# A change to a kernel

A Trainium2 kernel in Tile. Each change is traced through the code before it is run; then its result is given, and at the end why.

## The inputs

From the reference program:

~~~python
D_MODEL = 1024
BATCH = 1
SEQ = 512
DEPTH = 1
D_CONV = D_MODEL // 2
CONV_W = 3
D_RWKV = D_MODEL // 2
HEAD_SIZE = 64
N_HEADS = D_RWKV // HEAD_SIZE
DECAY_LORA = 64
ICLR_LORA = 64
GATE_LORA = 128
GN_EPS = 64e-5
D_FF = 2816
RMS_EPS = 1e-6
COLS_A = 3 * D_CONV
COLS_B = 3 * D_RWKV + DECAY_LORA + ICLR_LORA + GATE_LORA
COLS_G = 2 * D_MODEL
COLS_IN = COLS_A + COLS_B + COLS_G
SPLIT_B = [D_RWKV, 2 * D_RWKV, 3 * D_RWKV, 3 * D_RWKV + DECAY_LORA, 3 * D_RWKV + DECAY_LORA + ICLR_LORA]
_first_inputs = first_inputs
_narrow_inputs = first_inputs
DEPTH_2 = 2
GRID_W = 64
MIX_WIDTH = 2 * D_MODEL
FOURIER_WIDTH = MIX_WIDTH // 2
N_FOURIER_GROUPS = 4
FOURIER_GROUP = FOURIER_WIDTH // N_FOURIER_GROUPS
ATTN_WIDTH = MIX_WIDTH - FOURIER_WIDTH
HEAD_DIM = 128
N_Q_HEADS = ATTN_WIDTH // HEAD_DIM
N_KV_HEADS = 2
Q_PER_KV = N_Q_HEADS // N_KV_HEADS
KV_WIDTH = N_KV_HEADS * HEAD_DIM
Q_BLOCK = 128
ROPE_THETA = 10000.0
ROPE_AXIS_DIM = HEAD_DIM // 2
N_RNN_BLOCKS = 16
def setup_inputs(seed=0):
    out = dict(first_inputs(seed))
    for name, value in second_inputs(seed + 1).items():
        if name != "x":
            out[name + "_2"] = value
    return out
def setup_inputs(seed=0):
    import zlib
    import numpy as np
    out = dict(_drawn_inputs(seed))
    spreads = {}
    factors = {'even_norm_2': 8.0,
     'even_w_in_2': 5.885,
     'fourier_w_2': 5.977,
     'q_gain_2': 8.0,
     'k_gain_2': 8.0,
     'even_w_out_2': 5.898,
     'odd_norm_2': 64.0,
     'odd_w_in_2': 26.776,
     'conv_w_2': 27.6,
     'conv_b_2': 64.0,
     'gate_a_w_2': 64.0,
     'gate_a_b_2': 64.0,
     'gate_x_w_2': 60.144,
     'gate_x_b_2': 64.0,
     'rglru_lambda_2': 64.0,
     'odd_w_out_2': 26.592,
     'final_norm_2': 8.091}
    for name, (base, spread) in spreads.items():
        noise = np.random.default_rng([zlib.crc32(name.encode()), seed]).standard_normal(out[name].shape)
        drawn = base * np.exp(spread * noise) if base else spread * noise
        out[name] = __import__('jax').numpy.asarray(drawn.astype(out[name].dtype))
    for name, factor in factors.items():
        out[name] = (out[name] * factor).astype(out[name].dtype)
    return out
~~~

## The kernel

This version passes the check below. Parts that the changes do not touch are left out, as marked.

~~~python
import heapq
import numpy as np
import concourse.bass as bass
import concourse.tile as tile
from concourse import mybir
F32 = mybir.dt.float32
F32R = mybir.dt.float32r
AF = mybir.ActivationFunctionType
ALU = mybir.AluOpType
AX = mybir.AxisListType
PSUM = bass.MemoryType.PSUM
S = 512
D = 1024
_PI = 128 * 128 + 128
def _mats(t, tp):
    return bass.AP(tensor=t.tensor, offset=t.offset + 4 * tp * _PI, ap=[[128, 128], [_PI, 4], [1, 128]])
def _diag(t, r0, nr):
    return bass.AP(tensor=t.tensor, offset=t.offset + r0 * 128, ap=[[32 * 128 + 32, 32], [128, nr], [1, 32]])
KT = 8
KAPPA = -0.6065306597126334
_VECS = [
    ("ffn1_norm", 8), ("mix_norm", 8), ("ffn2_norm", 8), ("final_norm", 8),
# ... lines 23 to 28 left out
_VOFF = {}
_NV = 0
for _n, _c in _VECS:
    _VOFF[_n] = _NV
    _NV += _c
def _vec_cols(a):
    return np.ascontiguousarray(a).reshape(-1, 128).T
def _groups(w, kt, nc):
    k, n = w.shape
    return np.ascontiguousarray(
        w.reshape(kt, 128, n // nc, nc).transpose(2, 1, 0, 3))
def _down_groups(w, k0, nk, nc=128):
    return _groups(np.ascontiguousarray(w[k0 * 128:(k0 + nk) * 128]), nk, nc)
_CST = ["ident", "ones", "bones", "mS", "mI", "mST", "m32"]
_COFF = {n: i * 128 for i, n in enumerate(_CST)}
_COFF["i64"] = len(_CST) * 128
_COFF["e32"] = _COFF["i64"] + 64
_COFF["eps"] = _COFF["e32"] + 256
_COFF["reset"] = _COFF["eps"] + 4
_NC = _COFF["reset"] + 512
def _const_block():
    c = np.zeros((128, _NC), np.float64)
    p = np.arange(128)[:, None]
    q = np.arange(128)[None, :]
    same = (p // 64) == (q // 64)
    m = {
        "ident": p == q,
        "ones": np.ones((128, 128)),
        "bones": same,
        "mS": same & (p < q),
        "mI": same & (p <= q),
        "mST": same & (q < p),
    }
    for b in (32,):
        m[f"m{b}"] = (p // (2 * b) == q // (2 * b)) & (p % (2 * b) < b) & (q % (2 * b) >= b)
    for n in _CST:
        c[:, _COFF[n]:_COFF[n] + 128] = m[n]
    c[:, _COFF["i64"]:_COFF["i64"] + 64] = (p % 64) == np.arange(64)[None, :]
    c[:, _COFF["e32"]:_COFF["e32"] + 256] = np.repeat(np.eye(32).reshape(4, 256), 32, 0)
    c[:, _COFF["eps"]] = 1e-6
    c[:, _COFF["eps"] + 1] = 64e-5
    c[:, _COFF["eps"] + 3] = 1.0
    c[:, _COFF["reset"]:_COFF["reset"] + 512] = (np.arange(512) % 64 != 0)[None, :]
    return c.astype(np.float32)
def _rope_block():
    t = np.arange(512)
    row = (t // 64).astype(np.float32)
    col = (t % 64).astype(np.float32)
    inv = (np.float32(10000.0) ** (-np.arange(0, 64, 2, dtype=np.float32) / np.float32(64))).astype(np.float32)
    ar = (row[:, None] * inv[None]).astype(np.float32).astype(np.float64)
    ac = (col[:, None] * inv[None]).astype(np.float32).astype(np.float64)
    c = np.concatenate([np.cos(ar), np.cos(ar), np.cos(ac), np.cos(ac)], 1)
    s = np.concatenate([-np.sin(ar), np.sin(ar), -np.sin(ac), np.sin(ac)], 1)
    o = np.stack([c, s]).reshape(2, 4, 128, 128).transpose(2, 0, 1, 3)
    return np.ascontiguousarray(o).astype(np.float32)
def _dft1_block():
    c = np.arange(256)
    j = np.arange(256)
    ang = 2 * np.pi * ((c[:, None] * np.where(j < 129, j, j - 128)[None]) % 256) / 256
    t = np.where((j < 129)[None], np.cos(ang), np.sin(ang))
    return np.ascontiguousarray(t.reshape(2, 128, 256).transpose(1, 0, 2)).astype(np.float32)
def _dft2_block():
    s = np.arange(256)
    j = np.arange(256)
    sc = 1.0 / np.sqrt(512.0 * 256.0)
    out = np.zeros((2, 2, 256, 256))
    for e in range(2):
        ang = 2 * np.pi * ((s[:, None] * (2 * j + e)[None]) % 512) / 512
        out[0, e] = np.cos(ang) * sc
        out[1, e] = np.sin(ang) * sc
    out = out.reshape(2, 2, 2, 128, 256).transpose(3, 0, 1, 2, 4)
    return np.ascontiguousarray(out).astype(np.float32)
def layout(i):
    f = lambda n: np.asarray(i[n], dtype=np.float32)
    o = {}
    o["xT"] = np.ascontiguousarray(f("x")[0].T).reshape(8, 128, 512).transpose(1, 0, 2).copy()
    o["vec"] = np.ascontiguousarray(np.concatenate([_vec_cols(f(n)) for n, _ in _VECS], 1))
    o["cst"] = _const_block()
# ... lines 107 to 146 left out
def _mask(ap):
    t = ap.tensor
    dims = list(ap.ap)
    ps, pn = dims[0]
    n = 1
    for s in list(t.shape)[1:]:
# ... lines 153 to 158 left out
    for st, cnt in dims[1:]:
        if cnt == 1 or st == 0:
            continue
        if abs(st) == 1 and g > 1:
            lo = min(0, st * (cnt - 1))
            new = set()
# ... lines 165 to 172 left out
    for q in pos:
        m |= 1 << (q // g)
    return t.name, p0, p0 + int(pn), m
_TABLES = {"exp": ("Exp", "Tanh"), "sig": ("Sigmoid", "Tanh"), "sqrt": ("Sqrt",), "silu": ("Silu", "Tanh")}
_FUNCS = {"Exp", "Tanh", "Sigmoid", "Sqrt", "Silu"}
class Rec:
# ... lines 179 to 191 left out
    def tile(self, ap, tag, slots, whole=False):
        self.tag[ap.tensor.name] = (tag, whole)
        self.size[tag] = slots
        return ap
    def add(self, eng, fn, args, kw, alts=()):
# ... lines 197 to 236 left out
        return o
    def copy(self, out, in_, engs=("scalar", "vector")):
        f = {"scalar": "copy", "vector": "tensor_copy"}
        a = [(e, f[e], (out, in_), {}) for e in engs]
        return self.add(*a[0], alts=a[1:])
    def tt(self, out, a, b, op, engs=("vector", "gpsimd")):
        l = [(e, "tensor_tensor", (out, a, b, op), {}) for e in engs]
        return self.add(*l[0], alts=l[1:])
    def schedule(self, hold=2000.0):
        ops = self.ops
        n = len(ops)
        first, uses = {}, {}
# ... lines 249 to 261 left out
        use = {t: np.zeros(n + 1, np.int32) for t in self.size}
# ... lines 263 to 275 left out
        at = {e: 0.0 for e in engs}
# ... lines 277 to 288 left out
        def room(o):
            if o.seq > front + self.ahead.get(o.fn, self.ahead[None]):
                return False
            for nm in o.touch:
                if nm in first and nm not in held:
                    t = self.tag[nm][0]
                    if free[t] <= 0:
                        return False
                    f = first[nm]
                    if f > front and use[t][front:f].max() >= self.size[t]:
                        return False
            return True
# ... lines 301 to 313 left out
        while len(order) < n or ends:
# ... lines 315 to 328 left out
            for e in engs:
# ... lines 330 to 338 left out
                while ready[e]:
# ... lines 340 to 350 left out
                    if o.table is not None and table is not None and o.table not in _TABLES[table]:
                        wait = False
                        for f in _TABLES[table]:
                            l = tabs.get(f, ())
                            while l and l[0].eng is not None:
                                l.pop(0)
                            wait = wait or (l and l[0].seq < o.seq)
                        if wait and now - o.ready[e] < hold:
                            keep.append(it)
                            poll = min(poll, o.ready[e] + hold)
# ... lines 361 to 434 left out
    def emit(self, tc):
        prev = None
        after = mybir.DependencyInfo(mybir.DependencyClass.NoSync, mybir.DependencyReason.DATA)
        for o in self.order:
            o.ins = getattr(getattr(self.nc, o.eng), o.fn)(*o.args, **o.kw)
            if prev is not None:
                tc.add_manual_dep(o.ins.ins, prev.ins.ins.name, after, reason="order of issue")
            prev = o
class _Eng:
    def __init__(self, rec, name):
        self._r, self._n = rec, name
    def __getattr__(self, fn):
        return lambda *a, **k: self._r.add(self._n, fn, a, k)
def _elems(ap):
    n = 1
    for s in list(ap.shape)[1:]:
        n *= int(s)
    return n
def _run(ap):
    n = 1
    for st, cnt in reversed(list(ap.ap)[1:]):
        if st != n and cnt > 1:
            break
        n *= cnt
    return 4 * n
_LAT = {
# ... lines 461 to 499 left out
class Net:
    def __init__(self, tc, a, ctx, wbufs=(3, 4, 4), slots=76):
        self.tc, self.a = tc, a
        self.nc = self.rec = Rec(tc.nc)
        self.cp = ctx.enter_context(tc.tile_pool(name="cst", bufs=1))
        self.wp = ctx.enter_context(tc.tile_pool(name="wgt", bufs=1))
        self.wbufs = dict(zip(("raw", "wh", "wl"), wbufs))
        self.tp = ctx.enter_context(tc.tile_pool(name="act", bufs=1))
        self.sp = ctx.enter_context(tc.tile_pool(name="small", bufs=4))
        self.pm = ctx.enter_context(tc.tile_pool(name="pmm", bufs=8, space=PSUM))
        self.dp = ctx.enter_context(tc.tile_pool(name="dram", bufs=1, space=bass.MemoryType.DRAM))
# ... lines 511 to 514 left out
        self.cst = self.cp.tile([128, _NC], F32, name="cst")
        self.vec = self.cp.tile([128, _NV], F32, name="vec")
# ... lines 517 to 519 left out
        self.ident = self.c("ident")
        self.cr = {}
        for m in ("ones", "bones"):
            self.cr[m] = self.cp.tile([128, 128], F32R, name="r" + m)
# ... lines 524 to 526 left out
        self.one = self.cst[:, _COFF["eps"] + 3:_COFF["eps"] + 4]
    def c(self, n, w=128):
        return self.cst[:, _COFF[n]:_COFF[n] + w]
    def v(self, n, i=0):
        o = _VOFF[n] + i
        return self.vec[:, o:o + 1]
    def nm(self, p):
        self.n += 1
        return f"{p}{self.n}"
    def T(self, dt=F32, shape=(128, 512), p="t"):
        return self.rec.tile(self.tp.tile(list(shape), dt, tag="t", name=self.nm(p), bufs=self.slots),
                             "t", self.slots)
    def sm(self, n, tag=None, bufs=None):
        tag, bufs = tag or f"s{n}", bufs or 8
        return self.rec.tile(self.sp.tile([128, n], F32, tag=tag, name=self.nm("s"), bufs=bufs), tag, bufs)
    def P(self, shape=(128, 512)):
        return self.rec.tile(self.pm.tile(list(shape), F32, tag="m", name=self.nm("pm")), "m", 8, True)
    def W(self, shape=(128, 512)):
        return self.rec.tile(self.pm.tile(list(shape), F32, tag="m", name=self.nm("pw")), "m", 8, True)
    def wt(self, shape, dt, tag):
        n = self.wbufs[tag]
        return self.rec.tile(self.wp.tile(list(shape), dt, tag=tag, name=self.nm(tag), bufs=n), tag, n)
    def run(self):
        self.rec.schedule()
        self.rec.emit(self.tc)
    def D(self, p):
        t = self.rec.tile(self.dp.tile([8, _PI], F32, name=self.nm(p)), "dram", 99, True)
        return t
    def load_x(self, ap, after=None):
        self.x = [self.T(p="x") for _ in range(KT)]
        for k in range(KT):
            o = self.nc.sync.dma_start(out=self.x[k], in_=ap[:, k])
            if after is not None:
                o.deps.append(after)
    def store_x(self):
        t = self.dp.tile([128, 8, 512], F32, name=self.nm("xd"))
        for k in range(KT):
            self.nc.sync.dma_start(out=t[:, k], in_=self.x[k])
        return t
    def wload(self, ap, shape):
        nc = self.nc
        raw = self.wt(shape, F32, "raw")
        nc.sync.dma_start(out=raw, in_=ap)
        h = self.wt(shape, F32R, "wh")
        l = self.wt(shape, F32R, "wl")
        nc.copy(h, raw)
        nc.vector.tensor_tensor(l, raw, h.bitcast(F32), ALU.subtract)
        return h, l
    def group(self, name, g):
        ap = self.a[name]
        return self.wload(ap[g], ap.shape[1:])
    def group_tm(self, g):
        return [self.wload(self.a["e_qkv"][g][:, i], (128, 4, 256)) for i in range(2)]
    def mm3(self, out, wh, wl, xh, xl, start, stop):
        nc = self.nc
        nc.tensor.matmul(out, wh, xh, start=start, stop=False)
        nc.tensor.matmul(out, wh, xl, start=False, stop=False)
        nc.tensor.matmul(out, wl, xh, start=False, stop=stop)
    def gemm(self, out, w, xs, m=0, start=True, stop=True):
        h, l = w
        n = len(xs)
        for k, (xh, xl) in enumerate(xs):
            self.mm3(out, h[:, k, m * 128:(m + 1) * 128], l[:, k, m * 128:(m + 1) * 128], xh, xl,
                     start and k == 0, stop and k == n - 1)
    def split(self, src, dt_shape=(128, 512)):
        h = self.T(F32R, dt_shape, "h")
        l = self.T(F32R, dt_shape, "l")
        self.nc.copy(h, src)
        self.nc.vector.tensor_tensor(l, src, h.bitcast(F32), ALU.subtract)
        return h, l
    def split_scaled(self, src, g):
        h = self.T(F32R, p="xh")
        l = self.T(F32R, p="xl")
        self.nc.scalar.activation(h, src, AF.Copy, scale=g)
        self.nc.vector.scalar_tensor_tensor(l, src, g, h.bitcast(F32), op0=ALU.mult, op1=ALU.subtract)
        return h, l
# ... lines 603 to 619 left out
    def fold(self, ps, m, t):
        nc = self.nc
        h, l = self.split(t)
        nc.tensor.matmul(ps, self.cr[m], h, start=True, stop=False)
        nc.tensor.matmul(ps, self.cr[m], l, start=False, stop=True)
    def rsqrt(self, out, ps, scale, eps):
        nc = self.nc
        r = self.T(p="rt", shape=out.shape)
        nc.scalar.activation(r, ps, AF.Sqrt, bias=self.eps6, scale=scale)
        nc.vector.reciprocal(out, r)
        nc.scalar.activation(r, out, AF.Square)
        nc.vector.scalar_tensor_tensor(r, ps, eps / scale, r, op0=ALU.add, op1=ALU.mult)
        nc.vector.tensor_scalar(r, r, -0.5 * scale, 1.5, op0=ALU.mult, op1=ALU.add)
        nc.vector.tensor_tensor(out, out, r, ALU.mult)
    def rms(self, gname):
        xs = [self.split_scaled(self.x[k], self.v(gname, k)) for k in range(KT)]
        self.rec.bias = self.late
        ps = self.sumsq()
        rstd = self.T(p="rstd")
        self.rsqrt(rstd, ps, 1.0 / D, 1e-6)
        self.rec.bias = 0
        return xs, rstd
# ... lines 642 to 645 left out
        for ch, nk in enumerate((8, 8, 6)):
# ... lines 647 to 668 left out
    def mixer(self):
        nc, tc = self.nc, self.tc
        self._mixer()
    def _w_in(self, t):
        ps = self.P()
        self.gemm(ps, self.group("w_in", t), self.xs)
        return ps
    def _shifted(self, t, ps):
        nc = self.nc
        i = t - 12
        p = self.T()
        nc.vector.tensor_tensor(p, ps, self.rstd, ALU.mult)
        o = self.T(p="sh")
        nc.scalar.activation(o, p, AF.Copy, scale=self.omu[:, i:i + 1])
        nc.vector.scalar_tensor_tensor(o[:, 1:512], p[:, 0:511], self.v("mu_b", i), o[:, 1:512],
                                       op0=ALU.mult, op1=ALU.add)
        return o
    def _mixer(self):
        nc = self.nc
        V, G, A, PE = nc.vector, nc.gpsimd, nc.scalar, nc.tensor
        self.xs, self.rstd = self.rms("mix_norm")
        xd = self.store_x()
        self.omu = self.sp.tile([128, 14], F32, tag="omu", name="omu", bufs=1)
        V.tensor_scalar(self.omu, self.vec[:, _VOFF["mu_b"]:_VOFF["mu_b"] + 14], -1.0, 1.0, op0=ALU.mult, op1=ALU.add)
        self.oka = self.sp.tile([128, 4], F32, tag="oka", name="oka", bufs=1)
# ... lines 694 to 727 left out
        def gate(t):
            s = self.T(p="gt")
            V.tensor_tensor(s, self._w_in(t), self.rstd, ALU.mult)
            A.activation(s, s, AF.Sigmoid)
            return s
        def out_a(h):
            w = self.group("w_out_a", h)
            for m in range(2):
                ps = self.P()
                self.gemm(ps, w, ya, m)
                s = gate(26 + 2 * h + m)
                V.tensor_tensor(s, s, ps, ALU.mult)
                ga.append(s)
        def pair(j):
            rkv = [self._shifted(t, self._w_in(t)) for t in (12 + j, 16 + j, 20 + j)]
            return self.pair(j, *rkv)
        def gates(a, b):
            gb.extend(gate(34 + i) for i in range(a, b))
# ... lines 746 to 749 left out
        p1 = pair(1)
# ... lines 751 to 753 left out
        p2 = pair(2)
# ... lines 755 to 757 left out
        p3 = pair(3)
# ... lines 759 to 779 left out
    def pair(self, j, rF, kF, vF):
        nc = self.nc
        V, G, A, PE = nc.vector, nc.gpsimd, nc.scalar, nc.tensor
        v = self.v
        ch = lambda t: t.rearrange("p (c i) -> p c i", c=8)
        lwh, lwl = self.lw
        cols = slice(j * 128, j * 128 + 128)
        pw = self.P()
        self.mm3(pw, lwh[0:64, 0, cols], lwl[0:64, 0, cols], self.tw[0][0:64], self.tw[1][0:64], True, True)
        sw = self.T()
        A.activation(sw, pw, AF.Sigmoid, bias=v("w0", j))
# ... lines 791 to 793 left out
        A.activation(ic, pa, AF.Sigmoid, bias=v("a0", j))
        pg = self.P()
        self.mm3(pg, lwh[:, 1, cols], lwl[:, 1, cols], self.sg[0], self.sg[1], True, True)
        gF = self.T(p="g")
        A.copy(gF, pg)
        cs = self.T()
        V.tensor_tensor_scan(cs, self.cst[:, _COFF["reset"]:_COFF["reset"] + 512], sw, 0.0, op0=ALU.mult, op1=ALU.add)
        csm = self.T()
        V.tensor_tensor(ch(csm), ch(cs), ch(cs)[:, :, 31:32].to_broadcast([128, 8, 64]), ALU.subtract)
        F = self.sm(8)
        V.tensor_copy(F[:, 7:8], csm[:, 511:512])
        V.tensor_tensor(F[:, 0:7].unsqueeze(2), ch(csm)[:, 0:7, 63:64], ch(cs)[:, 1:8, 31:32], ALU.add)
        G.tensor_tensor(sw, csm, sw, ALU.subtract)
        A.activation(sw, sw, AF.Exp, scale=KAPPA)
        eR = self.T()
        A.activation(eR, csm, AF.Exp, scale=KAPPA)
        A.activation(csm, csm, AF.Exp, scale=-KAPPA)
        eB = csm
        A.activation(F, F, AF.Exp, scale=KAPPA)
        q = self.T()
        A.activation(q, kF, AF.Square, scale=v("k_k", j))
        ss = self.P()
        self.fold(ss, "bones", q)
        V.tensor_scalar(q, ss, 1e-24, None, op0=ALU.max)
        A.activation(q, q, AF.Sqrt)
# ... lines 819 to 821 left out
        AR = [self.T(shape=(128, 2, 2, 128), p="ar") for _ in range(2)]
        BK = [self.T(shape=(128, 2, 2, 128), p="bk") for _ in range(2)]
        tv = lambda t, h: t[:, 256 * h:256 * h + 256].rearrange("p (a i) -> p a i", a=2)
        for h in range(2):
            V.scalar_tensor_tensor(AR[h][:, :, 0], tv(rn, h), -1.0, tv(sw, h), op0=ALU.mult, op1=ALU.mult)
            G.tensor_tensor(AR[h][:, :, 1], tv(rF, h), tv(eR, h), ALU.mult)
        V.tensor_tensor(rn, rn, ic, ALU.mult)
        for h in range(2):
            V.tensor_tensor(BK[h][:, :, 0], tv(rn, h), tv(eB, h), ALU.mult)
        V.tensor_scalar(ic, ic, v("k_a", j), self.oka[:, j:j + 1], op0=ALU.mult, op1=ALU.add)
        G.tensor_tensor(kF, kF, ic, ALU.mult)
        for h in range(2):
            G.tensor_tensor(BK[h][:, :, 1], tv(kF, h), tv(eB, h), ALU.mult)
        V.scalar_tensor_tensor(rF, rF, v("r_k", j), kF, op0=ALU.mult, op1=ALU.mult)
        pb = self.P()
        self.fold(pb, "bones", rF)
        bon = self.T(p="bon")
        V.tensor_tensor(bon, vF, pb, ALU.mult)
        ab = [self.chunk_ab(AR[tp], BK[tp]) for tp in range(2)]
        TTs = self.inverse32(ab, j)
        return j, AR, BK, F, vF, ab, TTs, bon, gF
    def pair_out(self, j, AR, BK, F, vF, ab, TTs, bon, gF):
        nc = self.nc
        V, G, A, PE = nc.vector, nc.gpsimd, nc.scalar, nc.tensor
        v = self.v
        ch = lambda t: t.rearrange("p (c i) -> p c i", c=8)
        BH = [self.T(p="bh"), self.T(p="kh")]
        for i in range(2):
            for h in range(2):
                G.tensor_tensor(BH[i][:, 256 * h:256 * h + 256].rearrange("p (a c i) -> p a c i", a=2, c=2),
                                BK[h][:, :, i].rearrange("p a (c i) -> p a c i", c=2),
                                F[:, 4 * h:4 * h + 4].rearrange("p (a c) -> p a c", a=2).unsqueeze(3)
                                .to_broadcast([128, 2, 2, 64]), ALU.mult)
        dF = self.T(p="dF")
        G.tensor_tensor(ch(dF), self.c("i64", 64).unsqueeze(1).to_broadcast([128, 8, 64]),
                        F.unsqueeze(2).to_broadcast([128, 8, 64]), ALU.mult)
        pv = self.W((128, 4, 128))
        for t in range(4):
            PE.transpose(pv[:, t], vF[:, t * 128:(t + 1) * 128], self.ident)
        vT = self.T(shape=(128, 4, 128), p="vT")
        A.copy(vT, pv)
        zb = [self.T(shape=(128, 4, 128), p="zb") for _ in range(2)]
        for z in zb:
            G.memset(z, 0.0)
        zc = lambda c: zb[c // 4][:, c % 4]
        st = []
        for tp in range(2):
            st.append(self.batch(AR[tp], BK[tp], BH, dF, vT, tp, ab[tp], TTs[tp]))
        for tp in range(2):
            MT, N, _, _ = st[tp]
            for c in range(4):
                cc = 4 * tp + c
                if cc == 7:
                    break
                if cc == 0:
                    for hh in range(2):
                        r = slice(hh * 64, hh * 64 + 64)
                        A.copy(zc(1)[r, r], N[r, 0])
                    continue
                pz = self.W((128, 64))
                for hh in range(2):
                    r = slice(hh * 64, hh * 64 + 64)
                    PE.matmul(pz[r], MT[r, c], zc(cc)[r, r], start=True, stop=True)
                for hh in range(2):
                    r = slice(hh * 64, hh * 64 + 64)
                    V.tensor_tensor(zc(cc + 1)[r, r], pz[r], N[r, c], ALU.add)
        py = self.W((128, 4, 128))
        for tp in range(2):
            _, _, QG, Rh = st[tp]
            for tt in range(2):
                t = 2 * tp + tt
                for c in range(2):
                    r = slice(c * 64, c * 64 + 64)
                    last = t == 0 and c == 0
                    for hh in range(2):
                        PE.matmul(py[r, t, hh * 64:hh * 64 + 64], QG[hh][:, tt, c * 64:c * 64 + 64],
                                  vT[:, t, hh * 64:hh * 64 + 64], start=hh == 0, stop=last and hh == 1)
                    if not last:
                        PE.matmul(py[r, t], Rh[:, tt, c * 64:c * 64 + 64], zc(2 * t + c), start=False, stop=True)
        yv = py.rearrange("p a (h i) -> p (a h) i", h=2)
        s8 = self.sm(8)
        V.tensor_reduce(s8, yv, axis=AX.X, op=ALU.add)
        V.tensor_scalar(s8, s8, 1.0 / 64, None, op0=ALU.mult)
        yc = self.T(shape=(128, 8, 64), p="yc")
        V.tensor_tensor(yc, yv, s8.unsqueeze(2).to_broadcast([128, 8, 64]), ALU.subtract)
        y2 = self.T(shape=(128, 8, 64), p="y2")
        A.activation(y2, yc, AF.Square)
        v8 = self.sm(8)
        V.tensor_reduce(v8, y2, axis=AX.X, op=ALU.add)
# ... lines 911 to 918 left out
        V.tensor_tensor(r8, r8, t8, ALU.mult)
        V.tensor_tensor(yc, yc, r8.unsqueeze(2).to_broadcast([128, 8, 64]), ALU.mult)
        pt = self.W((128, 4, 128))
        yt = yc.rearrange("p (a h) i -> p a (h i)", h=2)
        for t in range(4):
            PE.transpose(pt[:, t], yt[:, t], self.ident)
        o = self.T(p="yo")
        V.tensor_scalar(o, pt.rearrange("p a i -> p (a i)"), v("ln_x_w", j), v("ln_x_b", j), op0=ALU.mult, op1=ALU.add)
# ... lines 927 to 929 left out
    def chunk_ab(self, AR, BK):
        V, PE = self.nc.vector, self.nc.tensor
        X = [self.W((128, 2, 128)) for _ in range(2)]
        for tt in range(2):
            for hh in range(2):
                r = slice(hh * 64, hh * 64 + 64)
                PE.matmul(X[hh][:, tt], BK[r, tt, 0], AR[r, tt, 0], start=True, stop=True)
        ab = self.T(shape=(128, 4, 128), p="ab")
        b2 = lambda m: m.unsqueeze(1).to_broadcast([128, 2, 128])
        for hh in range(2):
            V.tensor_tensor(ab[:, 2 * hh:2 * hh + 2], X[hh], b2(self.c("mS")), ALU.mult)
        return ab
    def inverse32(self, ab, j):
        nc = self.nc
        V = nc.vector
        dab, dtt = self.dab[j % 2], self.dtt[j % 2]
        for tp in range(2):
            nc.sync.dma_start(out=_mats(dab, tp), in_=ab[tp])
        N = []
        for i in range(2):
# ... lines 950 to 954 left out
        U = self.T(p="u32")[:, 0:256].rearrange("p (r t) -> p r t", r=8)
        q = self.T(p="q32")
        V.tensor_copy(U, self.cst[:, _COFF["e32"]:_COFF["e32"] + 256].rearrange("p (r t) -> p r t", r=8))
        for t in range(1, 32):
            p = q[:, 0:8 * t + 8].rearrange("p (r k) -> p r k", r=8)
            for i in range(2):
                k0, k1 = 16 * i, min(t + 1, 16 * i + 16)
                if k0 < k1:
                    V.tensor_tensor(p[:, :, k0:k1], U[:, :, k0:k1],
                                    N[i][:, 0:k1 - k0, t:t + 1].rearrange("p k o -> p o k").to_broadcast([128, 8, k1 - k0]),
                                    ALU.mult)
            V.tensor_reduce(U[:, :, t:t + 1].rearrange("p r o -> p (r o)"), p, axis=AX.X, op=ALU.add)
# ... lines 967 to 969 left out
        for tp in range(2):
            t = self.T(shape=(128, 4, 128), p="TT")
            nc.sync.dma_start(out=t, in_=_mats(dtt, tp))
            out.append(t)
        return out
    def batch(self, AR, BK, BH, dF, vT, tp, ab, TT):
        nc = self.nc
        V, G, A, PE = nc.vector, nc.gpsimd, nc.scalar, nc.tensor
        c = self.c
        b4 = lambda m: m.unsqueeze(1).to_broadcast([128, 4, 128])
        b2 = lambda m: m.unsqueeze(1).to_broadcast([128, 2, 128])
        X = [self.W((128, 2, 128)) for _ in range(2)]
        Y = [self.W((128, 2, 2, 128)) for _ in range(2)]
        for tt in range(2):
            for hh in range(2):
                r = slice(hh * 64, hh * 64 + 64)
                PE.matmul(X[hh][:, tt], BK[r, tt, 0], AR[r, tt, 1], start=True, stop=True)
                PE.matmul(Y[hh][:, tt, 0], BK[r, tt, 1], AR[r, tt, 1], start=True, stop=True)
                PE.matmul(Y[hh][:, tt, 1], AR[r, tt, 0], BK[r, tt, 1], start=True, stop=True)
        ak = self.T(shape=(128, 4, 128), p="ak")
        R = [self.T(shape=(128, 2, 192), p="R") for _ in range(2)]
        RK = [self.T(shape=(128, 2, 192), p="RK") for _ in range(2)]
        for hh in range(2):
            V.tensor_tensor(R[hh][:, :, 0:128], X[hh], b2(c("mI")), ALU.mult)
            V.tensor_tensor(RK[hh][:, :, 0:128], Y[hh][:, :, 0], b2(c("mI")), ALU.mult)
            V.tensor_tensor(ak[:, 2 * hh:2 * hh + 2], Y[hh][:, :, 1], b2(c("mST")), ALU.mult)
        pa = self.W((128, 2, 128))
        pb = self.W((128, 2, 2, 128))
        for tt in range(2):
            t = 2 * tp + tt
            PE.transpose(pa[:, tt], AR[:, tt, 0], self.ident)
            for i in range(2):
                PE.transpose(pb[:, i, tt], BH[i][:, t * 128:(t + 1) * 128], self.ident)
        aTRh = self.T(shape=(128, 2, 2, 128), p="aT")
        aT, Rh = aTRh[:, 0], aTRh[:, 1]
        A.copy(aT, pa)
        for hh in range(2):
            k = slice(hh * 64, hh * 64 + 64)
            A.copy(R[hh][:, :, 128:192], pb[:, 0, :, k])
            A.copy(RK[hh][:, :, 128:192], pb[:, 1, :, k])
        ps = self.W((128, 4, 128))
        for q in range(4):
            PE.transpose(ps[:, q], TT[:, q], self.ident)
        T = self.T(shape=(128, 4, 128), p="TN")
        A.copy(T, ps)
        for m in (32,):
            XT = self.T(shape=(128, 4, 128), p="XT")
            G.tensor_tensor(XT, ab, b4(c(f"m{m}")), ALU.mult)
            p1 = self.W((128, 4, 128))
            for q in range(4):
                PE.matmul(p1[:, q], XT[:, q], T[:, q], start=True, stop=True)
            A.copy(XT, p1)
            p2 = self.W((128, 4, 128))
            for q in range(4):
                PE.matmul(p2[:, q], TT[:, q], XT[:, q], start=True, stop=True)
            if m < 32:
                p3 = self.W((128, 4, 128))
                for q in range(4):
                    PE.matmul(p3[:, q], XT[:, q], TT[:, q], start=True, stop=True)
            V.tensor_tensor(T, T, p2, ALU.add)
            if m < 32:
                V.tensor_tensor(TT, TT, p3, ALU.add)
        QG = []
        Dm = []
        for hh in range(2):
            pd = self.W((128, 2, 192))
            for tt in range(2):
                PE.matmul(pd[:, tt], T[:, 2 * hh + tt], R[hh][:, tt], start=True, stop=True)
            A.copy(R[hh], pd)
            Dm.append(R[hh])
        for hh in range(2):
            pq = self.W((128, 2, 192))
            for tt in range(2):
                PE.matmul(pq[:, tt], ak[:, 2 * hh + tt], Dm[hh][:, tt], start=True, stop=True)
            V.tensor_tensor(RK[hh], RK[hh], pq, ALU.add)
            QG.append(RK[hh])
        pr = self.W((128, 2, 128))
        for hh in range(2):
            r = slice(hh * 64, hh * 64 + 64)
            for tt in range(2):
                PE.matmul(pr[r, tt], aT[:, tt, r], Dm[hh][:, tt, 0:128], start=True, stop=True)
        V.tensor_tensor(Rh, pr, AR[:, :, 1], ALU.add)
        MN = self.T(shape=(128, 2, 4, 64), p="MN")
        MT, N = MN[:, 0], MN[:, 1]
        dv = dF.rearrange("p (t c i) -> p c t i", t=4, c=2)
        for cc in range(2):
            rc = slice(cc * 64, cc * 64 + 64)
            pm = self.W((128, 2, 2, 64))
            for hh in range(2):
                r = slice(hh * 64, hh * 64 + 64)
                for tt in range(2):
                    t = 2 * tp + tt
                    PE.matmul(pm[r, 0, tt], aT[rc, tt, r], Dm[hh][rc, tt, 128:192], start=True, stop=True)
                    PE.matmul(pm[r, 1, tt], QG[hh][rc, tt, 128:192], vT[rc, t, r], start=True, stop=True)
            mv = MT.rearrange("p (t c) i -> p c t i", c=2)
            nv = N.rearrange("p (t c) i -> p c t i", c=2)
            V.tensor_tensor(mv[:, cc], pm[:, 0], dv[:, cc, 2 * tp:2 * tp + 2], ALU.add)
            A.copy(nv[:, cc], pm[:, 1])
        return MT, N, QG, Rh
    def even(self):
        self._even()
    def _even(self):
        nc = self.nc
        V, G, A, PE = nc.vector, nc.gpsimd, nc.scalar, nc.tensor
        x = self.x
        g12 = self.sp.tile([128, 8], F32, tag="g12", name="g12", bufs=1)
        o1, o2 = _VOFF["final_norm"], _VOFF["even_norm_2"]
        V.tensor_tensor(g12, self.vec[:, o1:o1 + 8], self.vec[:, o2:o2 + 8], ALU.mult)
# ... lines 1078 to 1080 left out
        self.rsqrt(rstd1, s1, 1.0 / D, 1e-6)
        s2 = self.sumsq(lambda k: self.v("final_norm", k))
        rstd = self.T(p="rs")
        v2 = self.T()
# ... lines 1085 to 1089 left out
        for t in range(4):
            PE.transpose(pt[:, t], rstd[:, t * 128:(t + 1) * 128], self.ident)
        rt = self.sp.tile([128, 8], F32, tag="rt8", name="rt8", bufs=1)
        rt2 = self.sp.tile([128, 8], F32, tag="rt28", name="rt28", bufs=1)
# ... lines 1094 to 1106 left out
        for gp in range(2):
            fwr = self.wt((128, 2, 2, 256), F32, "raw")
            nc.sync.dma_start(out=fwr, in_=self.a["fw"][:, :, 2 * gp:2 * gp + 2])
            gs = slice(0, 2)
            p = self.T(shape=(128, 2, 256))
            m = self.T(shape=(128, 2, 256))
# ... lines 1113 to 1118 left out
        for g in range(4):
# ... lines 1120 to 1128 left out
            for tp in range(2):
                ps = self.P((128, 2, 256))
                for tt in range(2):
                    sl = slice((2 * tp + tt) * 128, (2 * tp + tt) * 128 + 128)
                    for k in range(2):
                        self.mm3(ps[:, tt], fs[k][0][:, sl], fs[k][1][:, sl], d1h[:, k], d1l[:, k], k == 0, k == 1)
                pp.append(ps)
            b = self.T(shape=(128, 2, 256))
            A.copy(b, pp[1])
            s = self.T(shape=(128, 2, 256))
            d = self.T(shape=(128, 2, 256))
# ... lines 1140 to 1142 left out
            def seq(col, tr):
                ps = self.P((128, 2, 256))
                for e in range(2):
                    h, l = sd[e]
                    for k in range(2):
                        self.mm3(ps[:, e], h[:, k, col], l[:, k, col], d2h[tr][e][:, k], d2l[tr][e][:, k], k == 0, k == 1)
                return ps
            c1, c2 = slice(0, 128), slice(128, 256)
            pc = seq(c1, 0)
            C = self.split(pc, (128, 2, 256))
            pq = seq(c2, 1)
            Q = self.T(shape=(128, 2, 256))
            A.copy(Q, pq)
            pn = seq(c2, 0)
            V.tensor_copy(Q[0:1], pn[0:1])
            Qs = self.split(Q, (128, 2, 256))
            fl = lambda t: t.rearrange("p e j -> p (e j)")
            if g % 2 == 0:
                (ph, pl), (mh, ml) = [self.split(t, (128, 2, 256)) for t in fw[g // 2]]
            for m in range(2):
# ... lines 1163 to 1168 left out
                po = self.P((128, 2, 256))
                ms = slice(m * 128, m * 128 + 128)
                self.mm3(fl(po), ph[:, g % 2, ms], pl[:, g % 2, ms], fl(C[0]), fl(C[1]), True, False)
                self.mm3(fl(po), mh[:, g % 2, ms], ml[:, g % 2, ms], fl(Qs[0]), fl(Qs[1]), False, True)
# ... lines 1173 to 1177 left out
        def out(half, hs):
            for g in range(8):
                w = self.group(f"e_out{half}", g)
                ps = self.P()
                self.gemm(ps, w, hs)
                V.tensor_tensor(x[g], x[g], ps, ALU.add)
# ... lines 1184 to 1194 left out
        def tables(q):
            c = self.T(shape=(128, 4, 128), p="rope")
            G.tensor_tensor(c, rp[0], qkg[:, q].unsqueeze(1).to_broadcast([128, 4, 128]), ALU.mult)
            s = []
            for tp in range(2):
                t = self.T(shape=(128, 2, 2, 128), p="rope")
                for h in range(2):
                    G.tensor_tensor(t[:, :, h], rp[1][:, 2 * tp:2 * tp + 2],
                                    sw[:, q].unsqueeze(1).to_broadcast([128, 2, 128]), ALU.mult)
                s.append(t)
            return c, s
# ... lines 1206 to 1236 left out
        def to_fm(tiles, h):
            ps = self.W((128, 4, 128))
            for t in range(4):
                PE.transpose(ps[:, t], tiles[t // 2][:, 2 * (t % 2) + h], self.ident)
            return self.split(ps.rearrange("p t i -> p (t i)"))
        kt, ck = rot(4, tables(1))
        for tp in range(2):
# ... lines 1244 to 1246 left out
        vT = []
        for tp in range(2):
# ... lines 1249 to 1255 left out
        at = []
# ... lines 1257 to 1298 left out
    def gemm_tm(self, out, w, xs, t):
        sl = slice(t * 128, t * 128 + 128)
        n = len(xs)
        for k, (xh, xl) in enumerate(xs):
            h, l = w[k // 4]
            self.mm3(out, xh[:, sl], xl[:, sl], h[:, k % 4], l[:, k % 4], k == 0, k == n - 1)
    def odd(self):
        nc = self.nc
        V, G, A, PE = nc.vector, nc.gpsimd, nc.scalar, nc.tensor
# ... lines 1308 to 1311 left out
        t32 = lambda n: self.sp.tile([128, 32], F32, tag=n, name=n, bufs=1)
        ng, ab, z, z2, sr, c8, n8 = [t32(n) for n in ("ng", "ab", "z", "z2", "sr", "c8", "n8")]
        V.tensor_scalar(ng, lam, -1.0, None, op0=ALU.mult)
        V.tensor_tensor(ab, lam, ng, ALU.max)
        A.activation(ab, ab, AF.Exp, scale=-1.0)
        V.tensor_scalar(z, ab, 2.0, None, op0=ALU.add)
# ... lines 1318 to 1325 left out
        V.tensor_scalar(sr, sr, 16.0, None, op0=ALU.mult)
        V.tensor_scalar(ng, ng, 0.0, 8.0, op0=ALU.max, op1=ALU.mult)
        V.tensor_tensor(c8, sr, ng, ALU.add)
        V.tensor_scalar(n8, c8, -1.0, None, op0=ALU.mult)
        def conv(b):
            w = self.group("o_in", b)
            ps = self.P()
            self.gemm(ps, w, xs)
            xr = self.T()
            V.tensor_tensor(xr, ps, rstd, ALU.mult)
            xc = self.T(p="xc")
            V.tensor_scalar(xc, xr, v("conv_w_2", 32 + b), v("conv_b_2", b), op0=ALU.mult, op1=ALU.add)
            V.scalar_tensor_tensor(xc[:, 2:], xr[:, :510], v("conv_w_2", b), xc[:, 2:], op0=ALU.mult, op1=ALU.add)
            V.scalar_tensor_tensor(xc[:, 1:], xr[:, :511], v("conv_w_2", 16 + b), xc[:, 1:], op0=ALU.mult, op1=ALU.add)
            V.scalar_tensor_tensor(xc[:, :511], xr[:, 1:], v("conv_w_2", 48 + b), xc[:, :511], op0=ALU.mult, op1=ALU.add)
            return xc, self.split(xc)
# ... lines 1342 to 1378 left out
        def silu(b):
            w = self.group("o_in", 16 + b)
            ps = self.P()
            self.gemm(ps, w, xs)
            z = self.T()
            V.tensor_tensor(z, ps, rstd, ALU.mult)
            s = self.T(p="z")
            A.activation(s, z, AF.Sigmoid)
            nc.tt(s, s, z, ALU.mult)
            return s
        def gated(zs, hsum):
            out = []
            for s, h in zip(zs, hsum):
                nc.tt(s, s, h, ALU.mult)
                out.append(self.split(s))
            return out
# ... lines 1395 to 1425 left out
    def last_norm(self, hf):
        nc = self.nc
        V, G, A, PE = nc.vector, nc.gpsimd, nc.scalar, nc.tensor
# ... lines 1429 to 1440 left out
        on = self.c("ones")
        m = self.sm(2, tag="fn", bufs=8)
        for q, first in ((acc, True), (q7, False)):
# ... lines 1444 to 1465 left out
    def all(self):
        n = len(self.rec.ops)
        self.ffn("ffn1")
        w = [o for o in self.rec.ops[n:] if o.fn == "dma_start"][:2]
        l = [o for o in self.rec.ops[:n] if o.fn == "dma_start"]
        for i, o in enumerate([l[0], w[0]] + l[1:3] + [w[1]] + l[3:]):
            o.prio = i - 100.0
        self.mixer()
        self.ffn("ffn2")
        self.even()
        self.odd()
def kernel(**inputs):
# ... lines 1478 to 1483 left out
    for n, v in arrays.items():
        a[n] = nc.dram_tensor(n, v.shape, mybir.dt.from_np(v.dtype), kind="ExternalInput").ap()
    a["y"] = nc.dram_tensor("y", (128, 8, 512), F32, kind="ExternalOutput").ap()
# ... lines 1487 to 1495 left out
~~~

## The check

Each version is built for the chip and then run in the instruction-level simulator with its race detector on. The run must end, and the outputs must be finite and agree with the reference within bounds. A version can fail by a data race, a semaphore race, a deadlock, NaN or inf, wrong values, a read of memory that it has not written, or a refusal by the build. The simulator fills memory that was never written with NaN and refuses most reads of bytes that still belong to an earlier tile. Tile gives a tile its slot at its first write; tiles of one tag take their slots in the order in which the code first writes them, while other ready work may be reordered; a deadlock over slots is found when the kernel is built.

## Change 1, to the kernel above

~~~diff
--- before.py
+++ after.py
@@ -39,10 +39,11 @@
         w.reshape(kt, 128, n // nc, nc).transpose(2, 1, 0, 3))
 def _down_groups(w, k0, nk, nc=128):
     return _groups(np.ascontiguousarray(w[k0 * 128:(k0 + nk) * 128]), nk, nc)
-_CST = ["ident", "ones", "bones", "mS", "mI", "mST", "m32"]
+_CST = ["ident", "ones", "bones", "mS", "mST", "m32"]
 _COFF = {n: i * 128 for i, n in enumerate(_CST)}
 _COFF["i64"] = len(_CST) * 128
-_COFF["e32"] = _COFF["i64"] + 64
+_COFF["mI"] = _COFF["i64"] + 64
+_COFF["e32"] = _COFF["mI"] + 64
 _COFF["eps"] = _COFF["e32"] + 256
 _COFF["reset"] = _COFF["eps"] + 4
 _NC = _COFF["reset"] + 512
@@ -56,7 +57,6 @@
         "ones": np.ones((128, 128)),
         "bones": same,
         "mS": same & (p < q),
-        "mI": same & (p <= q),
         "mST": same & (q < p),
     }
     for b in (32,):
@@ -64,6 +64,7 @@
     for n in _CST:
         c[:, _COFF[n]:_COFF[n] + 128] = m[n]
     c[:, _COFF["i64"]:_COFF["i64"] + 64] = (p % 64) == np.arange(64)[None, :]
+    c[:, _COFF["mI"]:_COFF["mI"] + 64] = (p % 64) <= np.arange(64)[None, :]
     c[:, _COFF["e32"]:_COFF["e32"] + 256] = np.repeat(np.eye(32).reshape(4, 256), 32, 0)
     c[:, _COFF["eps"]] = 1e-6
     c[:, _COFF["eps"] + 1] = 64e-5
@@ -894,8 +895,8 @@
                     r = slice(c * 64, c * 64 + 64)
                     last = t == 0 and c == 0
                     for hh in range(2):
-                        PE.matmul(py[r, t, hh * 64:hh * 64 + 64], QG[hh][:, tt, c * 64:c * 64 + 64],
-                                  vT[:, t, hh * 64:hh * 64 + 64], start=hh == 0, stop=last and hh == 1)
+                        PE.matmul(py[r, t, hh * 64:hh * 64 + 64], QG[r, 2 * hh + tt, 0:64],
+                                  vT[r, t, hh * 64:hh * 64 + 64], start=hh == 0, stop=last and hh == 1)
                     if not last:
                         PE.matmul(py[r, t], Rh[:, tt, c * 64:c * 64 + 64], zc(2 * t + c), start=False, stop=True)
         yv = py.rearrange("p a (h i) -> p (a h) i", h=2)
@@ -977,22 +978,24 @@
         V, G, A, PE = nc.vector, nc.gpsimd, nc.scalar, nc.tensor
         c = self.c
         b4 = lambda m: m.unsqueeze(1).to_broadcast([128, 4, 128])
-        b2 = lambda m: m.unsqueeze(1).to_broadcast([128, 2, 128])
-        X = [self.W((128, 2, 128)) for _ in range(2)]
-        Y = [self.W((128, 2, 2, 128)) for _ in range(2)]
+        X = self.W((128, 2, 4, 64))
+        Y = self.W((128, 4, 128))
         for tt in range(2):
             for hh in range(2):
                 r = slice(hh * 64, hh * 64 + 64)
-                PE.matmul(X[hh][:, tt], BK[r, tt, 0], AR[r, tt, 1], start=True, stop=True)
-                PE.matmul(Y[hh][:, tt, 0], BK[r, tt, 1], AR[r, tt, 1], start=True, stop=True)
-                PE.matmul(Y[hh][:, tt, 1], AR[r, tt, 0], BK[r, tt, 1], start=True, stop=True)
+                q = 2 * hh + tt
+                for cc in range(2):
+                    k = slice(cc * 64, cc * 64 + 64)
+                    for i in range(2):
+                        PE.matmul(X[k, i, q], BK[r, tt, i, k], AR[r, tt, 1, k], start=True, stop=True)
+                PE.matmul(Y[:, q], AR[r, tt, 0], BK[r, tt, 1], start=True, stop=True)
         ak = self.T(shape=(128, 4, 128), p="ak")
-        R = [self.T(shape=(128, 2, 192), p="R") for _ in range(2)]
-        RK = [self.T(shape=(128, 2, 192), p="RK") for _ in range(2)]
-        for hh in range(2):
-            V.tensor_tensor(R[hh][:, :, 0:128], X[hh], b2(c("mI")), ALU.mult)
-            V.tensor_tensor(RK[hh][:, :, 0:128], Y[hh][:, :, 0], b2(c("mI")), ALU.mult)
-            V.tensor_tensor(ak[:, 2 * hh:2 * hh + 2], Y[hh][:, :, 1], b2(c("mST")), ALU.mult)
+        R = self.T(shape=(128, 4, 128), p="R")
+        RK = self.T(shape=(128, 4, 128), p="RK")
+        mI = c("mI", 64).unsqueeze(1).to_broadcast([128, 4, 64])
+        V.tensor_tensor(R[:, :, 0:64], X[:, 0], mI, ALU.mult)
+        V.tensor_tensor(RK[:, :, 0:64], X[:, 1], mI, ALU.mult)
+        V.tensor_tensor(ak, Y, b4(c("mST")), ALU.mult)
         pa = self.W((128, 2, 128))
         pb = self.W((128, 2, 2, 128))
         for tt in range(2):
@@ -1003,69 +1006,53 @@
         aTRh = self.T(shape=(128, 2, 2, 128), p="aT")
         aT, Rh = aTRh[:, 0], aTRh[:, 1]
         A.copy(aT, pa)
-        for hh in range(2):
-            k = slice(hh * 64, hh * 64 + 64)
-            A.copy(R[hh][:, :, 128:192], pb[:, 0, :, k])
-            A.copy(RK[hh][:, :, 128:192], pb[:, 1, :, k])
+        for i, r in ((0, R), (1, RK)):
+            A.copy(r.rearrange("p (h t) s -> p t h s", h=2)[:, :, :, 64:128],
+                   pb[:, i].rearrange("p t (h s) -> p t h s", h=2))
         ps = self.W((128, 4, 128))
         for q in range(4):
             PE.transpose(ps[:, q], TT[:, q], self.ident)
         T = self.T(shape=(128, 4, 128), p="TN")
         A.copy(T, ps)
-        for m in (32,):
-            XT = self.T(shape=(128, 4, 128), p="XT")
-            G.tensor_tensor(XT, ab, b4(c(f"m{m}")), ALU.mult)
-            p1 = self.W((128, 4, 128))
-            for q in range(4):
-                PE.matmul(p1[:, q], XT[:, q], T[:, q], start=True, stop=True)
-            A.copy(XT, p1)
-            p2 = self.W((128, 4, 128))
-            for q in range(4):
-                PE.matmul(p2[:, q], TT[:, q], XT[:, q], start=True, stop=True)
-            if m < 32:
-                p3 = self.W((128, 4, 128))
-                for q in range(4):
-                    PE.matmul(p3[:, q], XT[:, q], TT[:, q], start=True, stop=True)
-            V.tensor_tensor(T, T, p2, ALU.add)
-            if m < 32:
-                V.tensor_tensor(TT, TT, p3, ALU.add)
-        QG = []
-        Dm = []
-        for hh in range(2):
-            pd = self.W((128, 2, 192))
-            for tt in range(2):
-                PE.matmul(pd[:, tt], T[:, 2 * hh + tt], R[hh][:, tt], start=True, stop=True)
-            A.copy(R[hh], pd)
-            Dm.append(R[hh])
-        for hh in range(2):
-            pq = self.W((128, 2, 192))
-            for tt in range(2):
-                PE.matmul(pq[:, tt], ak[:, 2 * hh + tt], Dm[hh][:, tt], start=True, stop=True)
-            V.tensor_tensor(RK[hh], RK[hh], pq, ALU.add)
-            QG.append(RK[hh])
-        pr = self.W((128, 2, 128))
+        XT = self.T(shape=(128, 4, 128), p="XT")
+        G.tensor_tensor(XT, ab, b4(c("m32")), ALU.mult)
+        first = lambda t: t.rearrange("p (b h i) -> p b h i", b=2, h=2)[:, :, 0]
+        p1 = self.W((128, 4, 2, 32))
+        for q in range(4):
+            PE.matmul(p1[:, q], XT[:, q], first(T[:, q]), start=True, stop=True)
+        x1 = XT.rearrange("p q (h i) -> p h q i", h=2)[:, 0].rearrange("p q (b i) -> p q b i", b=2)
+        A.copy(x1, p1)
+        p2 = self.W((128, 4, 2, 32))
+        for q in range(4):
+            PE.matmul(p2[:, q], TT[:, q], x1[:, q], start=True, stop=True)
+        t1 = T.rearrange("p q (b h i) -> p q b h i", b=2, h=2)[:, :, :, 0]
+        V.tensor_tensor(t1, t1, p2, ALU.add)
+        pd = self.W((128, 4, 128))
+        for q in range(4):
+            PE.matmul(pd[:, q], T[:, q], R[:, q], start=True, stop=True)
+        A.copy(R, pd)
+        pq = self.W((128, 4, 128))
+        for q in range(4):
+            PE.matmul(pq[:, q], ak[:, q], R[:, q], start=True, stop=True)
+        V.tensor_tensor(RK, RK, pq, ALU.add)
+        MN = self.T(shape=(128, 2, 4, 64), p="MN")
+        MT, N = MN[:, 0], MN[:, 1]
+        pr = self.W((128, 2, 2, 128))
+        pn = self.W((128, 4, 64))
         for hh in range(2):
             r = slice(hh * 64, hh * 64 + 64)
             for tt in range(2):
-                PE.matmul(pr[r, tt], aT[:, tt, r], Dm[hh][:, tt, 0:128], start=True, stop=True)
-        V.tensor_tensor(Rh, pr, AR[:, :, 1], ALU.add)
-        MN = self.T(shape=(128, 2, 4, 64), p="MN")
-        MT, N = MN[:, 0], MN[:, 1]
-        dv = dF.rearrange("p (t c i) -> p c t i", t=4, c=2)
-        for cc in range(2):
-            rc = slice(cc * 64, cc * 64 + 64)
-            pm = self.W((128, 2, 2, 64))
-            for hh in range(2):
-                r = slice(hh * 64, hh * 64 + 64)
-                for tt in range(2):
-                    t = 2 * tp + tt
-                    PE.matmul(pm[r, 0, tt], aT[rc, tt, r], Dm[hh][rc, tt, 128:192], start=True, stop=True)
-                    PE.matmul(pm[r, 1, tt], QG[hh][rc, tt, 128:192], vT[rc, t, r], start=True, stop=True)
-            mv = MT.rearrange("p (t c) i -> p c t i", c=2)
-            nv = N.rearrange("p (t c) i -> p c t i", c=2)
-            V.tensor_tensor(mv[:, cc], pm[:, 0], dv[:, cc, 2 * tp:2 * tp + 2], ALU.add)
-            A.copy(nv[:, cc], pm[:, 1])
-        return MT, N, QG, Rh
+                q = 2 * hh + tt
+                for cc in range(2):
+                    k = slice(cc * 64, cc * 64 + 64)
+                    PE.matmul(pr[r, tt, cc], aT[k, tt, r], R[k, q], start=True, stop=True)
+                    PE.matmul(pn[r, 2 * tt + cc], RK[k, q, 64:128], vT[k, 2 * tp + tt, r], start=True, stop=True)
+        V.tensor_tensor(Rh.rearrange("p t (c i) -> p t c i", c=2), pr[:, :, :, 0:64],
+                        AR[:, :, 1].rearrange("p t (c i) -> p t c i", c=2), ALU.add)
+        V.tensor_tensor(MT.rearrange("p (t c) i -> p t c i", c=2), pr[:, :, :, 64:128],
+                        dF.rearrange("p (t c i) -> p t c i", t=4, c=2)[:, 2 * tp:2 * tp + 2], ALU.add)
+        A.copy(N, pn)
+        return MT, N, RK, Rh
     def even(self):
         self._even()
     def _even(self):
~~~

### Trace

1. The diff, hunk by hunk.
- Hunks 1 to 3: "mI" leaves `_CST` and becomes a 64-column block `(p % 64) <= col` after "i64". `_NC` shrinks by 64.
- Hunk 4 (`pair_out`): the `py` matmul takes `QG[r, 2*hh+tt, 0:64]` and `vT[r, t, ...]`, so K is 64 rows at partition c*64.
- Hunk 5 (`batch`, head): `X[0]`, `X[1]` merge into one PSUM tile (128,2,4,64) and `Y[0]`, `Y[1]` into one (128,4,128), tag "m". `R` and `RK` become single (128,4,128) SBUF tiles, tag "t".
- Hunk 6 (`batch`, tail): one copy per `R`/`RK` into columns 64:128. `p1` and `p2` become (128,4,2,32). `pd` and `pq` become single tiles. `pr` (128,2,2,128) and `pn` (128,4,64) replace `pr` and the per-`cc` tiles `pm`. `RK` is returned in place of `QG`.

2. Constants. Six names give `i64` = 768, `mI` = 832, `e32` = 896, `eps` = 1152, `reset` = 1156, `_NC` = 1668. Printed readers go through `_COFF`, and `c("mI", 64)` reads 832:896, which the new line fills. The load of `cst` in `__init__` is left out.

3. Space. `X` is 2·4·64 = 512 fp32, and `Y`, `pd`, `pq`, `pr` are 512 each: one 2 KiB bank apiece. `p1`, `p2`, `pn` hold 256. `R` and `RK` are 2048 bytes, the size of a default `T()`. `batch` now takes fewer tiles of both tags.

4. Who writes before the first read? `X[k, i, q]` runs over both k, both i and q = 0, 2, 1, 3, so all of `X` is written. `Y[:, q]` covers q = 0..3. `R[:, :, 0:64]` comes from the mask multiply. Columns 64:128 come from the copy with view "p (h t) s -> p t h s", whose index 2h+t equals q. `x1` is `XT[:, q, 0:64]`, written from `p1` before `p2` reads it. `pr[r, tt, cc]` and `pn[r, 2*tt+cc]` cover both halves of the partitions. No unwritten read turns up.

5. Values of the compact layout. The old `R[hh][:, tt, 0:128]` was masked by `same & (p <= q)`, so only the diagonal 64×64 blocks were non-zero. The new `X[k, i, q]` computes exactly those blocks, and `(p % 64) <= col` is the same triangle. `ak` is block-diagonal by 64 through `mST`. `pd` and `pq` then act on each chunk's rows separately, provided `T` is block-diagonal too. `pr[r, tt, cc] = aT[k, tt, r].T @ R[k, q]` gives the old `pr` block in columns 0:64 and the old `pm[r, 0, tt]` in 64:128. The views "(t c)" and "(c i)" match the old index order of `Rh`, `MT`, `N` and `dF`. In hunk 4 the old lhsT column block c was zero outside rows c*64.., so K = 64 gives the same product.

6. The m32 step. `m32` keeps rows with p % 64 < 32, so `XT.T @ T` is non-zero only in the columns where those rows of `T` are. With `T` block-diagonal by 32, these are the columns that `first` selects. The lines that fill `dtt` in `inverse32` are left out, so this step stays conditional and carries no verdict.

7. Legality. Each matmul has lhsT and rhs starting at the same partition (0 or 64): `BK[r]`/`AR[r]`, `aT[k]`/`R[k]`, `RK[k]`/`vT[k]`, `QG[r]`/`vT[r]`. Outputs start at 0 or 64. Each VectorE op has one PSUM input, and GpSimd touches only `XT`, `ab` and `cst`. The new views have at most three free dims. Nothing printed calls for a refusal.

8. Accumulation flags. Every matmul in `batch` has `start=True, stop=True`. A later start clears bits but not data, so the packed results survive. The flags on `py` are unchanged, and each (t, c) group finishes before the next starts on those quadrants.

9. Row tiles in `X` and `Y`. The row tile follows from the start partition of the operands, here `r`. Trip tt = 0 in code order:
- hh = 0, rows 0:64: `X[0:64,0,0]`, `X[0:64,1,0]`, `X[64:128,0,0]`, `X[64:128,1,0]`, `Y[:,0]`.
- hh = 1, rows 64:128: `X[0:64,0,2]`, `X[0:64,1,2]`, `X[64:128,0,2]`, `X[64:128,1,2]`, `Y[:,2]`.

Trip tt = 1 repeats this with q = 1 and q = 3. So quadrants 0 and 1 of the `X` bank take writes from row tile 0 and from row tile 64, likewise quadrants 2 and 3, and all four quadrants of the `Y` bank. Does anything keep them apart in time?

The Trainium skill, page "TensorE: Matmul & The Clock Gate", states that matmuls start and end in program order, but that matmuls in distinct row groups run concurrently, starting a few nanoseconds apart. Order of start and end therefore does not exclude overlap. The Trainium skill, page "PSUM — Partial Sum Buffer", states that different row tiles may not use one bank at the same time, that software must synchronise them, and that such writes to one bank × quadrant raised the collision error at four or more fp32 columns. These matmuls write 64 and 128 columns.

Tile gives two TensorE instructions queue order only. `emit` adds only `DependencyClass.NoSync` edges, which carry no wait. The readers of `X` and `Y` come after the whole loop, so no cross-engine wait falls between the hh = 0 and hh = 1 writes. The old code closed this with `X[hh]` and `Y[hh]`, one bank per row tile, and the diff removes that split. `add` and `schedule` are partly left out; they set the order of issue, and in any order both row tiles write the same bank × quadrant. The suspicion runs through to an unordered bank conflict.

10. Row tiles in `pr` and `pn`. For hh = 0, tt = 0: cc = 0 writes `pr[0:64,0,0]` and `pn[0:64,0]` from rows 0:64. Then cc = 1 writes `pr[0:64,0,1]` and `pn[0:64,1]` from rows 64:128. The last trip (hh = 1, tt = 1) does the same on partitions 64:128. The removed `pm = self.W(...)` inside the `cc` loop gave each row tile its own bank. This is the same fault, with the conflicting writes two instructions apart, met later in `batch`.

11. Row tiles in `py`. Rows c*64 write partitions c*64, so the two 64-row tiles land on different quadrants. The `Rh` matmul with K = 128 then adds to the same quadrants; the Trainium skill does not say how tiles of different modes interact. This place comes after both calls of `batch` and cannot be first.

12. Weighing. Space, initialisation, flags and operand rules close, and the algebra matches where its lines are printed. The conflict of step 9 lies in the first `batch` call (tp = 0) and holds for every order of issue. Step 10 repeats it, and step 11 is only possible and later. The build has no printed reason to refuse, so the forecast is a PSUM bank conflict between two TensorE row tiles on `X` or `Y`, reported as a data race.

Verdict before the run: it fails with a data race (chance of passing: 10 in 100).

### Result

The version failed with a data race.

~~~text
PsumBankConflict: PSUM bank conflict (core 0): PE WRITE(pw659_736) and the earlier PE WRITE(pw659_736) both use PSUM bank 0, partitions 0-31, and nothing orders them: the earlier instruction is PE instruction #2206 and engine PE is only synchronized with PE instructions through #2200. PSUM collision: two Tensor Engine matmuls from different row tiles (stationary operands at SBUF partitions 0 and 64, tiling mode 64x128) write the same PSUM bank quadrant (partitions 0-127 and 0-127) without ordering. The PE array runs different row tiles of one tiling mode concurrently; on trn2 this is NRT error 1004 (PSUM_COLLISION) at 4 or more fp32 columns per matmul and silently wrong sums at 1-2 columns.
Prior Instruction I-5947 :  PE Matmult out=[dt.float32@pw659_736_set:[[512, 128], [1, 128]]] in=[dt.float32@bk506_583_set+128:[[512, 64], [1, 128]], dt.float32@ar504_581_set:[[512, 64], [1, 128]]] start_tensor_calc=True stop_tensor_calc=True tile_size=(64, 128) tile_position=(0, 0) 
Current Instruction I-5965 :  PE Matmult out=[dt.float32@pw659_736_set+256:[[512, 128], [1, 128]]] in=[dt.float32@bk506_583_set+32896:[[512, 64], [1, 128]], dt.float32@ar504_581_set+32768:[[512, 64], [1, 128]]] start_tensor_calc=True stop_tensor_calc=True tile_size=(64, 128) tile_position=(64, 0) 
~~~

## Trying a fix

Step 9 found this: `pw659_736` is `Y`. I-5947 writes `Y[:, 0]` from SBUF partition 0, and I-5965 writes `Y[:, 2]`, offset +256, from partition 64. The repair tried here gives each row tile a bank of its own, also for step 10's `pr` and `pn`.

~~~diff
--- before.py
+++ after.py
@@ -979,6 +979,6 @@
         c = self.c
         b4 = lambda m: m.unsqueeze(1).to_broadcast([128, 4, 128])
-        X = self.W((128, 2, 4, 64))
-        Y = self.W((128, 4, 128))
+        X = [self.W((128, 2, 2, 64)) for _ in range(2)]
+        Y = [self.W((128, 2, 128)) for _ in range(2)]
         for tt in range(2):
             for hh in range(2):
@@ -988,13 +988,16 @@
                     k = slice(cc * 64, cc * 64 + 64)
                     for i in range(2):
-                        PE.matmul(X[k, i, q], BK[r, tt, i, k], AR[r, tt, 1, k], start=True, stop=True)
-                PE.matmul(Y[:, q], AR[r, tt, 0], BK[r, tt, 1], start=True, stop=True)
+                        PE.matmul(X[hh][k, i, tt], BK[r, tt, i, k], AR[r, tt, 1, k], start=True, stop=True)
+                PE.matmul(Y[hh][:, tt], AR[r, tt, 0], BK[r, tt, 1], start=True, stop=True)
         ak = self.T(shape=(128, 4, 128), p="ak")
         R = self.T(shape=(128, 4, 128), p="R")
         RK = self.T(shape=(128, 4, 128), p="RK")
-        mI = c("mI", 64).unsqueeze(1).to_broadcast([128, 4, 64])
-        V.tensor_tensor(R[:, :, 0:64], X[:, 0], mI, ALU.mult)
-        V.tensor_tensor(RK[:, :, 0:64], X[:, 1], mI, ALU.mult)
-        V.tensor_tensor(ak, Y, b4(c("mST")), ALU.mult)
+        mI = c("mI", 64).unsqueeze(1).to_broadcast([128, 2, 64])
+        mST = c("mST").unsqueeze(1).to_broadcast([128, 2, 128])
+        for hh in range(2):
+            qs = slice(2 * hh, 2 * hh + 2)
+            V.tensor_tensor(R[:, qs, 0:64], X[hh][:, 0], mI, ALU.mult)
+            V.tensor_tensor(RK[:, qs, 0:64], X[hh][:, 1], mI, ALU.mult)
+            V.tensor_tensor(ak[:, qs], Y[hh], mST, ALU.mult)
         pa = self.W((128, 2, 128))
         pb = self.W((128, 2, 2, 128))
@@ -1038,6 +1041,5 @@
         MN = self.T(shape=(128, 2, 4, 64), p="MN")
         MT, N = MN[:, 0], MN[:, 1]
-        pr = self.W((128, 2, 2, 128))
-        pn = self.W((128, 4, 64))
+        pm = [self.W((128, 2, 192)) for _ in range(2)]
         for hh in range(2):
             r = slice(hh * 64, hh * 64 + 64)
@@ -1046,11 +1048,14 @@
                 for cc in range(2):
                     k = slice(cc * 64, cc * 64 + 64)
-                    PE.matmul(pr[r, tt, cc], aT[k, tt, r], R[k, q], start=True, stop=True)
-                    PE.matmul(pn[r, 2 * tt + cc], RK[k, q, 64:128], vT[k, 2 * tp + tt, r], start=True, stop=True)
-        V.tensor_tensor(Rh.rearrange("p t (c i) -> p t c i", c=2), pr[:, :, :, 0:64],
-                        AR[:, :, 1].rearrange("p t (c i) -> p t c i", c=2), ALU.add)
-        V.tensor_tensor(MT.rearrange("p (t c) i -> p t c i", c=2), pr[:, :, :, 64:128],
-                        dF.rearrange("p (t c i) -> p t c i", t=4, c=2)[:, 2 * tp:2 * tp + 2], ALU.add)
-        A.copy(N, pn)
+                    PE.matmul(pm[cc][r, tt, 0:128], aT[k, tt, r], R[k, q], start=True, stop=True)
+                    PE.matmul(pm[cc][r, tt, 128:192], RK[k, q, 64:128], vT[k, 2 * tp + tt, r], start=True, stop=True)
+        dv = dF.rearrange("p (t c i) -> p c t i", t=4, c=2)
+        mv = MT.rearrange("p (t c) i -> p c t i", c=2)
+        nv = N.rearrange("p (t c) i -> p c t i", c=2)
+        for cc in range(2):
+            k = slice(cc * 64, cc * 64 + 64)
+            V.tensor_tensor(Rh[:, :, k], pm[cc][:, :, 0:64], AR[:, :, 1, k], ALU.add)
+            V.tensor_tensor(mv[:, cc], pm[cc][:, :, 64:128], dv[:, cc, 2 * tp:2 * tp + 2], ALU.add)
+            A.copy(nv[:, cc], pm[cc][:, :, 128:192])
         return MT, N, RK, Rh
     def even(self):
~~~

Each `X[hh]`, `Y[hh]` and `pm[cc]` is a separate bank that only one row tile writes, so no order of issue brings the conflict back there. The head again takes four of eight slots; each `pm[cc]` holds 384 of 512 fp32. The main risk is `py`, where 64-row matmuls share quadrants with the 128-row `Rh` matmul. The left-out `dtt` fill also leaves the m32 values conditional. A pass is more likely than not. Chance of passing: 80 in 100.

The patched version passed the check.

The pass confirms that giving each row tile its own bank removes the reported conflict on `Y`. The splits of `X` and of `pr`/`pn` were not tested alone, and the patched version was not run on a chip. The patch cures the fault without an added wait. It gives up the merged `X` and `Y`, the shared `pr` and `pn`, and the merged readers of these tiles. It keeps the compact layout, the merged `pd` and `pq`, `R`, `RK` and the m32 step. The check asked for no other edit.

## Why change 1 failed

The rule comes from the Trainium skill, page "PSUM — Partial Sum Buffer": TensorE writes from different row tiles of one tiling mode must not share a bank × quadrant without synchronisation. Before the change, `X[hh]`, `Y[hh]` and the per-`cc` `pm` protected these lines, since each bank took writes from one row tile. A chip may be harmed too, where the writes overlap in time: the page reports error 1004 at four or more fp32 columns, and these matmuls write more.

The trace in hindsight. Step 9 decided it, and the result settles its "on `X` or `Y`" as `Y`. The `X` conflict comes earlier in code order yet went unreported, so it is unconfirmed. Step 12 goes too far with "holds for every order of issue": an order in which TensorE waits, between the two writes, for work that follows the first write's completion would separate them. For the same reason step 9 could not exclude a wait between the writes from the places of the readers alone, since `add` and `schedule` are partly left out. The `pr`/`pn` fault of step 10 was not run alone, and the patched version does not have it. Steps 2 and 6 rested on left-out lines; the patched version keeps that code and matches the reference. The patched version also keeps the mixed modes in `py`, and the check passed them; the question of step 11 stays open for the chip.

To carry over. When a change merges PSUM tiles or moves a PSUM allocation out of a loop, list the start partition of the operands for every matmul that writes the merged tile. Two different row tiles of one tiling mode on the same bank × quadrant need separate tiles, or a real wait or an explicit drain between them, because TensorE queue order does not keep them apart.
